# A change to a kernel

A Trainium2 kernel in raw Bass. Each change is traced through the code before it is run; then its result is given, and at the end why.

## The inputs

From the reference program:

~~~python
D_MODEL = 1024
BATCH = 1
SEQ = 512
DEPTH = 2
CHUNK = 64
N_A_LAYERS = DEPTH // 2
N_B_LAYERS = DEPTH - N_A_LAYERS
RET_HEADS = 8
RET_QK_DIM = D_MODEL // RET_HEADS
RET_V_DIM = 2 * RET_QK_DIM
RET_QK_WIDTH = RET_HEADS * RET_QK_DIM
RET_WIDTH = RET_HEADS * RET_V_DIM
RET_IN_WIDTH = 2 * RET_QK_WIDTH + 2 * RET_WIDTH
DIFF_HEADS = 8
DIFF_HEAD_DIM = D_MODEL // (2 * DIFF_HEADS)
DIFF_V_DIM = 2 * DIFF_HEAD_DIM
DIFF_QK_WIDTH = DIFF_HEADS * 2 * DIFF_HEAD_DIM
DIFF_WIDTH = DIFF_HEADS * DIFF_V_DIM
DIFF_IN_WIDTH = DIFF_QK_WIDTH + DIFF_WIDTH
KV_WIDTH = DIFF_QK_WIDTH + DIFF_WIDTH
ROPE_THETA = 10000.0
Q_BLOCK = 128
EPS = 1e-6
DEPTH_2 = 1
N_META = 16
D_FF = 2816
MLA_HEADS = 8
MLA_Q_RANK = 256
MLA_KV_RANK = 128
MLA_NOPE = 64
MLA_ROPE = 32
MLA_V = 64
GDN_HEADS = 8
GDN_DK = 64
GDN_DV = 64
CONV_K = 4
D_IN = sum(SPLITS)
GDN_CONV_CH = 2 * GDN_HEADS * GDN_DK + GDN_HEADS * GDN_DV
_drawn_inputs = setup_inputs
def setup_inputs(seed=0):
    out = dict(first_inputs(seed))
    for name, value in second_inputs(seed + 1).items():
        if name != "x":
            out[name + "_2"] = value
    return out
def setup_inputs(seed=0):
    import zlib
    import numpy as np
    out = dict(_drawn_inputs(seed))
    spreads = {}
    factors = {'kv_norm': 2.83,
     'lam_k1': 8.0,
     'lam_q2': 8.0,
     'sub_norm_b': 4.951,
     'ffn1_norm_2': 8.0,
     'mix_norm_2': 7.84,
     'q_norm_2': 8.0,
     'kv_norm_2': 23.967,
     'gdn_norm_2': 25.793,
     'ffn2_norm_2': 27.308,
     'final_norm_2': 8.171}
    for name, (base, spread) in spreads.items():
        noise = np.random.default_rng([zlib.crc32(name.encode()), seed]).standard_normal(out[name].shape)
        drawn = base * np.exp(spread * noise) if base else spread * noise
        out[name] = __import__('jax').numpy.asarray(drawn.astype(out[name].dtype))
    for name, factor in factors.items():
        out[name] = (out[name] * factor).astype(out[name].dtype)
    return out
~~~

## The kernel

This version passes the check below. Parts that the changes do not touch are left out, as marked.

~~~python
from contextlib import ExitStack
import numpy as np
import concourse.bass as bass
from concourse import mybir
F32 = mybir.dt.float32
F32R = mybir.dt.float32r
ALU = mybir.AluOpType
ACT = mybir.ActivationFunctionType
AX = mybir.AxisListType
P = 128
D = 1024
KC = D // P
SEQ = 512
META = 16
TOK = META + SEQ
HALF = TOK // 2
NT = SEQ // P
# ... lines 18 to 25 left out
MLA_NOPE, MLA_ROPE, MLA_V = 64, 32, 64
# ... lines 27 to 31 left out
UCOL = 256
UNIT = KC * UCOL
RAWS = 4
SPLITS = 3
# ... lines 36 to 60 left out
class Job:
    def __init__(self, units, at, fold=1, chunks=None, kc=KC, spread_after=None, ticks=None):
        self.units, self.fold, self.size, self.spread_after = units, fold, kc * UCOL, spread_after
        self.unit0, self.chunk0, self.tick0 = at
        self.end = (self.unit0 + units,
                    self.chunk0 + (2 * units // fold if chunks is None else chunks) + (spread_after is not None),
                    self.tick0 + (ticks or chunks or 2 * units))
def build(nc, A, out):
    ctx = ExitStack()
    with ctx:
# ... lines 71 to 76 stand in the diff
            at = ends[after] if over is None else starts[over]
            assert at + size <= LAST, (name, at + size - LAST)
            starts[name], ends[name] = at, at + size
            return nc.alloc_sbuf_tensor_at(name, list(shape), dt, offset=at)
        RES = place("residual", [P, KC, TOK], None)
        UH = place("u_hi", [P, KC, TOK], "residual", F32R)
        UL = place("u_lo", [P, KC, TOK], "u_hi", F32R)
        RAW = place("w_raw", [P, RAWS, UNIT], "u_lo")
        WH = place("w_hi", [P, SPLITS, UNIT], "w_raw", F32R)
        WL = place("w_lo", [P, RAWS, UNIT], None, F32R, over="w_raw")
# ... lines 87 to 90 left out
        SUMSQ = place("sumsq", [P, TOK], "ones")
        SQ = place("sq", [P, 2, TOK], "sumsq")
        TMP = place("tmp", [P, 2, TOK], "sq")
        SG = place("sg", [P, 2, TOK], "tmp")
        GAINS = place("gains", [P, P], "sg")
        GROW = place("gain_rows", [P, P], None, over="sumsq")
        STAT = place("stat", [P, 3, 8], "gains")
# ... lines 98 to 100 left out
        RSTD = place("rstd", [P, 8], "var_eps")
        MHALF = place("minus_half", [P, 8], "rstd")
# ... lines 103 to 116 left out
        X0 = place("x_rows", [P, NT, D], None, over="ret_v")
        M0 = place("meta_rows", [META, D], "x_rows")
# ... lines 119 to 133 left out
        RSUM = place("inv_sum", [P, 3, NT, 2], "exp_sum")
        COEF = place("coef", [P, 2], "inv_sum")
        SSQ = place("ssq", [P, NT], "coef")
# ... lines 137 to 212 left out
        PS = ctx.enter_context(nc.psum_tensor("ps", [P, 8, 512], F32))
        s_ident, s_ones, s_meta, s_gain0, s_gain, s_rope, s_w0, x_squared = [
# ... lines 215 to 217 left out
        rows_turned, rows_kept0, x_turned, x_kept = [
            sem(n) for n in ("rows_turned", "gains_kept", "x_turned", "x_kept")]
        raw_in = [sem(f"raw_in{i}") for i in range(RAWS)]
        hi_done, lo_done = sem("w_hi_done"), sem("w_lo_done")
        raw_half, hi_half, lo_half = sem("w_half_in"), sem("w_hi_half_done"), sem("w_lo_half_done")
# ... lines 223 to 230 left out
        t_done, uh_done, ul_done = sem("scaled_done"), sem("u_hi_done"), sem("u_lo_done")
# ... lines 232 to 295 left out
        j_ret_qk, j_ret_v, j_ret_gate = job(8), job(8), job(8, chunks=0)
# ... lines 297 to 315 left out
        for jb in (j_latent, j_delta):
# ... lines 317 to 368 left out
        SEQ_COLS, ALL_COLS, PLAIN = slice(META, TOK), slice(0, TOK), slice(0, SEQ)
# ... lines 370 to 386 left out
        def gain(name, k):
            return GAINS[:, gain_of[name] + k:gain_of[name] + k + 1]
# ... lines 389 to 455 left out
        FILL, FILL_BANKS, FILL_CHUNKS = 3 * KC, [6, 7], 2 * j_fill.units
# ... lines 457 to 542 left out
        def joined(ap, size, which):
            if len(ap.shape) == 2:
# ... lines 545 to 560 left out
        @block.sync
        def _(sp):
            sp.dma_start(IDENT[:, :], c_ident).then_inc(s_ident, 16)
            half = KC // 2 * UCOL
            for n, s in enumerate((raw_in[0], s_w0)):
                for t in range(2 * n, 2 * n + 2):
# ... lines 567 to 572 stand in the diff
                    if u == 0:
                        continue
                    if u >= RAWS:
                        sp.wait_ge(done, unit_ticks[u - RAWS])
                    if u == 1:
                        for a, landed in enumerate((raw_half, raw_in[u])):
                            sp.dma_start(RAW[:, u, a * UNIT // 2:(a + 1) * UNIT // 2].rearrange("p (c n) -> p c n", c=KC // 2),
                                         w_in_a[:, a * KC // 2:(a + 1) * KC // 2, UCOL:2 * UCOL]).then_inc(landed, 16)
                    else:
                        src(n // 4, n % 4, RAW[:, u % RAWS, :], raw_in[u % RAWS])
                    if u == 1:
# ... lines 584 to 589 stand in the diff
                                 w[:, :, bass.ds(4 * UCOL * i + (first + j * UCOL), UCOL)]).then_inc(s, 16)
                return f
            def folded(w, first, kc):
                def f(i, j, dst, s):
                    a = first + (j % 2) * kc
                    sp.dma_start(dst[:, 0:kc * UCOL].rearrange("p (c n) -> p c n", c=kc),
                                 w[:, a:a + kc, bass.ds(2 * UCOL * i + (j // 2) * UCOL, UCOL)]).then_inc(s, 16)
                return f
            load(j_ret_qk, cols(w_in_a, 0))
# ... lines 599 to 602 left out
            sp.wait_ge(yl_done, 2 * HEADS)
            sp.wait_ge(done, j_ret_out.end[2])
            sp.dma_start(DTAB[:, :, :], c_rope_diff).then_inc(s_rope, 16)
# ... lines 606 to 609 left out
            def pairs(w_gate, w_up, first):
                def f(i, j, dst, s):
                    w = (w_gate, w_up)[j % 2]
                    sp.dma_start(dst.rearrange("p (c n) -> p c n", c=KC),
                                 w[:, :, bass.ds(2 * UCOL * i + (first + (j // 2) * UCOL), UCOL)]).then_inc(s, 16)
                return f
            def down(w, first, kc):
                def f(i, j, dst, s):
                    sp.dma_start(dst[:, 0:kc * UCOL].rearrange("p (c n) -> p c n", c=kc),
# ... lines 619 to 628 left out
            def unit_dst(jb, n=0):
                u = jb.unit0 + n
                sp.wait_ge(done, unit_ticks[u - RAWS])
                return RAW[:, u % RAWS, :], raw_in[u % RAWS]
            gates_from = MLA_Q_RANK + MLA_KV_RANK + MLA_ROPE + 4 * GDN_WIDTH + 16
            def gate_unit(jb, n, gu):
                dst, s = unit_dst(jb, n)
                a = gates_from + gu % 2 * D + gu // 2 * UCOL
                sp.dma_start(dst.rearrange("p (c n) -> p c n", c=KC), w_in[:, :, a:a + UCOL]).then_inc(s, 16)
            def gate_kept(gate, semaphore, value):
                sp.wait_ge(semaphore, value)
                stage, _ = stage_of(gate)
                sp.dma_start(gate_store[gate], STAGE[stage][:, :]).then_inc(gate_stored[stage], 16)
# ... lines 642 to 646 left out
            for a, b, n in ((0, MLA_Q_RANK, MLA_KV_RANK + MLA_ROPE), (160, kr + 16, 16), (176, kr, 16),
                            (192, kr + MLA_ROPE + 3 * GDN_WIDTH, 64)):
                sp.dma_start(d3[:, :, a:a + n], w_in[:, :, b:b + n]).then_inc(s, 16)
            gate_unit(j_g1, 0, 1)
            dst, s = unit_dst(j_uq)
            for k in range(2):
                d3 = dst[:, 1024 * k:1024 * (k + 1)]
                for off, a, b, n in ((0, 0, 0, MLA_NOPE), (512, 0, MLA_NOPE, 32), (768, 0, MLA_NOPE + 16, 16),
                                     (768, 16, MLA_NOPE, 16)):
                    wide = MLA_NOPE if off == 0 else 32
                    sp.dma_start(d3[:, off:off + HEADS * wide].rearrange("p (h n) -> p h n", h=HEADS)[:, :, a:a + n],
                                 w_uq[:, k, :, b:b + n]).then_inc(s, 16)
            dst, s = unit_dst(j_ukv)
            for k in range(2):
                sp.dma_start(dst[:, 512 * k:512 * (k + 1)].rearrange("p (h n) -> p h n", h=HEADS),
                             w_ukv[:, :, MLA_NOPE * k:MLA_NOPE * (k + 1)]).then_inc(s, 16)
            sp.wait_ge(done, j_cq.tick0)
            sp.dma_start(MTAB[:, :, :], c_rope_mla).then_inc(s_rope, 16)
            sp.dma_start(CMASK[:, :], c_causal).then_inc(s_cmask, 16)
            sp.dma_start(ALROW[:, 0:8], A["a_log_2"]).then_inc(s_al, 16)
            sp.dma_start(ALROW[:, 8:16], A["dt_bias_2"]).then_inc(s_al, 16)
# ... lines 668 to 677 left out
            def gqkv_unit(n):
                dst, s = unit_dst(j_gqkv, n)
                sp.dma_start(dst.rearrange("p (c n) -> p c n", c=KC),
# ... lines 681 to 688 left out
            sp.wait_ge(kr_done, 4)
            sp.dma_start(TRI[:, :], c_tri).then_inc(s_tri, 16)
            first += 3 * GDN_WIDTH + 16
            def merge_unit(n):
                jb, w = ((j_latent, w_mla_o), (j_delta, w_gdn_o))[n // 2]
                dst, s = unit_dst(jb, n % 2)
                sp.dma_start(dst.rearrange("p (c n) -> p c n", c=4),
                             w[:, :, 2 * UCOL * (n % 2):2 * UCOL * (n % 2 + 1)]).then_inc(s, 16)
            for v in range(2):
                dst, s = unit_dst(j_fill, v)
                sp.dma_start(dst.rearrange("p (c n) -> p c n", c=KC),
# ... lines 700 to 709 left out
            for i, n in enumerate((2, 2, 5, 5)):
                sp.wait_ge(gate_stored[i], 16 * n)
            for q in range(2):
                for n in range(4):
                    if (q, n) == (1, 3):
                        for i in range(2):
                            sp.wait_ge(gate_stored[i], 16 * 3)
                    a = 4 * n + 2 * q
                    sp.dma_start(BACK[:, a:a + 2, :],
# ... lines 719 to 721 left out
            for t in range(NT):
                for a in range(2):
                    sp.wait_ge(row_half_done[a], t + 1)
                    sp.dma_start(out[0, P * t:P * (t + 1), 512 * a:512 * a + 512],
                                 OUTR[:, t, 512 * a:512 * a + 512]).then_inc(s_out, 16)
            sp.wait_ge(s_out, 32 * NT)
        @block.gpsimd
        def _(pool):
# ... lines 730 to 741 left out
            def lo_part(u, part, count):
                pool.wait_ge(hi_done, count)
                pool.tensor_tensor(WL[:, u % RAWS, part], RAW[:, u % RAWS, part], WH[:, u % SPLITS, part].bitcast(F32),
# ... lines 745 to 753 left out
            def root(name):
                n, cols = norms[name][:2]
                k, w = token_tiles(width_of(cols))
                pool.wait_ge(ms_done, n + 1)
                pool.tensor_tensor(STAT[0:w, 2, 0:k], STAT[0:w, 0, 0:k], MHALF[0:w, 0:k], ALU.pow).then_inc(root_done, 1)
            def residual_added(first):
                for k in range(1, KC):
                    pool.wait_ge(post_t, first + k + 1)
                    pool.tensor_tensor(RES[:, k, SEQ_COLS], RES[:, k, SEQ_COLS], TMP[:, k % 2, 0:SEQ],
# ... lines 763 to 773 stand in the diff
                lo(j_ret_gate.unit0 + h + 2)
                pool.wait_ge(ra_ve, h + 1)
                pool.tensor_tensor(RSTD[:, 0:NT], VEPS[:, 0:NT], MHALF[:, 0:NT], ALU.pow).then_inc(ra_rs, 1)
            split(j_ret_out)
            root("post0")
            residual_added(0)
            root("norm1")
# ... lines 781 to 792 left out
            root("post1")
            residual_added(KC)
            root("ffn1")
# ... lines 796 to 800 left out
            root("mix")
            for jb in (j_kvm, j_g1, j_uq):
                lo(jb.unit0)
            root("cq")
            lo(j_ukv.unit0)
            root("ckv")
# ... lines 807 to 867 left out
            root("ffn2")
# ... lines 869 to 871 left out
            root("final")
        @block.scalar
        def _(act):
            def hi_part(u, part, loaded):
                act.wait_ge(loaded, 16 * (u // RAWS + 1) + 16 * extra_loads(u))
                if u >= SPLITS:
                    act.wait_ge(done, unit_ticks[u - SPLITS])
                nc.scalar.activation(WH[:, u % SPLITS, part], RAW[:, u % RAWS, part], ACT.Copy).then_inc(hi_done, 1)
            def hi(u):
                if u < n_units:
                    hi_part(u, slice(0, size_of(u)), raw_in[u % RAWS])
            def next_hi(jb, i, j):
                u = jb.unit0 + 4 * i + j
                if u + 1 in seven_no and u not in seven_no:
                    return
                if u + 2 in seven_no:
                    first_rows_hi(u + 2)
                    last_rows_hi(u + 2)
                    summed_hi(u + 2)
                else:
                    hi(u + 2)
            def first_rows_hi(u):
                v = seven_no[u]
                a, b, half = u % RAWS, u % SPLITS, UNIT // 2
                act.wait_ge(done, unit_ticks[u - SPLITS])
                act.wait_ge(w_summed, 4 * v + 2)
                nc.scalar.activation(WH[:, b, 0:half], RAW[:, a, 0:half], ACT.Copy).then_inc(sum_hi, 1)
            def last_rows_hi(u):
                hi_part(u, slice(UNIT // 2, UNIT), raw_in[u % RAWS])
# ... lines 901 to 908 left out
            def square(src, q, width):
                if q >= 2:
                    act.wait_ge(sq_added, q - 1)
                nc.scalar.activation(halves(SQ[:, q % 2, 0:width]), src, ACT.Square).then_inc(sq_done, 1)
            def u_hi(name, k):
                cols = norms[name][1] if name != "norm1q" else SEQ_COLS
                nc.scalar.activation(UH[:, k, cols], RES[:, k, cols], ACT.Copy, scale=gain(name, k)).then_inc(uh_done, 1)
            def diagonal(name):
# ... lines 917 to 919 left out
                if n:
                    act.wait_ge(nb_done, n)
                for t in range(k):
                    last = nc.scalar.activation(DIAG[0:w, t * w:(t + 1) * w], IDENT[0:w, 0:w], ACT.Copy,
                                                scale=STAT[0:w, 2, t:t + 1])
                last.then_inc(diag_done, 1)
# ... lines 926 to 964 stand in the diff
                    wait(act, rope_done, 8 * i + max(2 * j + m - 1, 0))
                    nc.scalar.activation(SG[0:64, m, 0:SEQ], PS[64:128, 2 * slot, :], ACT.Copy).then_inc(shift_done, 1)
                    nc.scalar.activation(SG[64:128, m, 0:SEQ], PS[0:64, 2 * slot, :], ACT.Copy).then_inc(shift_done, 1)
            each(jb, body)
            jb = j_ret_v
            act.wait_ge(root_done, 1)
            def body(i, j):
                next_hi(jb, i, j)
                for m in range(2):
                    slot, uses = chunk_of(jb, i, j, m)
                    act.wait_ge(done, tick_of(jb, i, j, m))
                    for t in range(2):
                        last = nc.scalar.activation(V[:, NT * (4 * i + j) + 2 * m + t, :],
                                                    PS[:, 2 * slot, UCOL * t:UCOL * (t + 1)], ACT.Copy,
                                                    scale=STAT[:, 2, 2 * m + t:2 * m + t + 1])
# ... lines 980 to 984 left out
            for h in range(HEADS + 2):
# ... lines 986 to 988 left out
                if 1 <= h <= HEADS:
                    hi(j_ret_gate.unit0 + h + 1)
# ... lines 991 to 1004 left out
            def body(i, j):
                next_hi(jb, i, j)
                if j % 2:
                    for m in range(2):
# ... lines 1009 to 1012 left out
                        nc.scalar.activation(Y2[:, n, SEQ_COLS], acc(slot, SEQ), ACT.Copy,
                                             scale=gain("post0", n)).then_inc(ps_free[slot], 1)
            each(jb, body)
            def swap_quarters(jb, n0, scale):
                def body(i, j):
                    next_hi(jb, i, j)
                    for m in range(2):
# ... lines 1020 to 1022 left out
                        for a, b in ((0, 32), (32, 0), (64, 96), (96, 64)):
                            nc.scalar.activation(SG[a:a + 32, m, 0:SEQ], PS[b:b + 32, 2 * slot, :], ACT.Copy,
                                                 scale=scale).then_inc(shift_done, 1)
                each(jb, body)
            def keep_rows(jb, dst):
                def body(i, j):
                    next_hi(jb, i, j)
# ... lines 1030 to 1036 left out
                    for m in range(2):
                        slot, uses = chunk_of(jb, i, j, m)
                        act.wait_ge(done, tick_of(jb, i, j, m))
                        for t in range(2):
                            bank, c = row_half(jb, i, j, slot, t)
                            last = nc.scalar.activation(dst[:, 2 * m + t, UCOL * (4 * i + j):UCOL * (4 * i + j + 1)],
                                                        PS[:, bank, c:c + UCOL], ACT.Copy,
                                                        scale=STAT[:, 2, 2 * m + t:2 * m + t + 1])
# ... lines 1045 to 1057 left out
            for s in range(ITEMS + HEAD_LAG):
# ... lines 1059 to 1068 left out
                if s in (0, 9, 17, 25):
                    hi(j_diff_gate.unit0 + s // 8 + 2)
# ... lines 1071 to 1083 left out
                if s >= 7 and (s - 7) % NT == 0 and (s - 7) // NT < HEADS:
# ... lines 1085 to 1088 left out
                    for b in range(NT):
                        nc.scalar.activation(DSQ[:, b, :], PS[:, 6 + h % 2, P * b:P * (b + 1)], ACT.Square,
                                             scale=RSUM[:, h % 3, b, 0:1], accum_out=SSQ[:, b:b + 1]).then_inc(da_sq, 1)
                if s >= 5 and (s - 5) % NT == 0 and (s - 5) // NT < HEADS:
# ... lines 1093 to 1096 left out
                    nc.scalar.activation(GTANH[c % 2][:, :], GATE3[c % 3], ACT.Tanh, scale=0.5).then_inc(gate_tanh, 1)
# ... lines 1098 to 1102 left out
            def body(i, j):
                next_hi(jb, i, j)
                for m in range(2):
# ... lines 1106 to 1109 left out
                    nc.scalar.activation(Y2[:, n, SEQ_COLS], acc(slot, SEQ), ACT.Copy,
                                         scale=gain("post1", n)).then_inc(ps_free[slot], 1)
            each(jb, body)
            def ffn_act(name, number, after):
# ... lines 1114 to 1168 left out
                for part, (jg, jd) in enumerate(ffns[name]):
# ... lines 1170 to 1177 left out
                    def body(i, j):
                        if part == 0 and j < 2:
# ... lines 1180 to 1184 left out
                            nc.scalar.activation(UH[:, rows, cols], UN[:, rows, 0:width], ACT.Copy).then_inc(mix_hi, 1)
                        else:
                            next_hi(jd, i, j)
                        if part == len(FFN_PARTS) - 1:
                            for m in range(2):
# ... lines 1190 to 1192 left out
                                if after == "final":
                                    nc.scalar.activation(FN[:, k, :], RES[:, k, cols], ACT.Copy,
                                                         scale=gain(after, k)).then_inc(f_done, 1)
# ... lines 1196 to 1219 left out
            for name, dst, count in (("cq", CQH, 2), ("ckv", CKH, 1)):
                width = width_of(norms[name][1])
                diagonal(name)
                for k in range(count):
                    act.wait_ge(t_done, applied[name] - applied["cq"] + k + 1)
                    nc.scalar.activation(dst[:, k, :], TMP[:, k % 2, 0:width], ACT.Copy).then_inc(uh_done, 1)
                hi(j_ukv.unit0 if name == "cq" else j_gm.unit0)
            scale = float(MLA_NOPE + MLA_ROPE) ** -0.5
            for n in range(4):
# ... lines 1229 to 1232 left out
                nc.scalar.activation(QC[0:64, 2 * n + 1, :], PS[64:128, 2 * slot, :], ACT.Copy,
                                     scale=scale).then_inc(ps_free[slot], 1)
# ... lines 1235 to 1251 left out
            for s in range(HEADS * NT + MLA_LAG):
                if s < HEADS * NT:
# ... lines 1254 to 1259 left out
                    src = PS[:, k, 0:n] if n <= 512 else PS[:, k:k + 2, 0:HALF]
# ... lines 1261 to 1288 left out
            nc.scalar.activation(BETA[:, :, :], BA[:, :, 0:8], ACT.Exp, scale=-1.0).then_inc(g_act, 1)
# ... lines 1290 to 1322 left out
            for t in range(NT + 1):
# ... lines 1324 to 1340 left out
                while t < NT and next_unit < min(FILLED[t, "inv"] // 2 + 3, j_fill.units + 2):
                    hi(j_fill.unit0 + next_unit)
                    next_unit += 1
                if t == NT:
                    assert next_unit == j_fill.units + 2
                    hi(j_delta.unit0)
# ... lines 1347 to 1370 left out
            hi(j_delta.unit0 + 1)
# ... lines 1372 to 1378 left out
            hi(j_wout.unit0)
            for n in range(4):
# ... lines 1381 to 1383 left out
                if n == 1:
                    hi(j_wout.unit0 + 1)
            for j in range(j_wout.units):
                next_hi(j_wout, 0, j)
# ... lines 1388 to 1395 left out
            for t in range(NT):
                slot = row_slots[t]
                act.wait_ge(done, at_rows[2] + t + 1)
                nc.scalar.activation(OUTR[:, t, 0:512], PS[:, 2 * slot, :], ACT.Copy,
                                     scale=STAT[:, 2, t:t + 1]).then_inc(row_half_done[0], 1)
        @block.vector
        def _(dve):
# ... lines 1403 to 1411 left out
            def rstd(name):
                n, cols, _, _, features = norms[name]
                k, w = token_tiles(width_of(cols))
                sums = sums_at
                if name == "norm0":
                    dve.wait_ge(x_squared, NT)
                    sums = STAT[:, 0, :]
                else:
                    dve.wait_ge(ns_done, n)
                nc.vector.tensor_scalar(STAT[0:w, 0, 0:k], sums[0:w, 0:k], 1.0 / features, EPS, ALU.mult,
                                        ALU.add).then_inc(ms_done, 1)
# ... lines 1423 to 1436 left out
            def u_lo(name, k):
                cols = norms[name][1] if name != "norm1q" else SEQ_COLS
                dve.wait_ge(uh_done, applied[name] + k + 1)
                nc.vector.scalar_tensor_tensor(out=UL[:, k, cols], in0=RES[:, k, cols], scalar=gain(name, k),
                                               in1=UH[:, k, cols].bitcast(F32), op0=ALU.mult,
                                               op1=ALU.subtract).then_inc(ul_done, 1)
            def post(name, first, after):
                rstd(name)
                dve.wait_ge(nb_done, norms[name][0] + 1)
                for k in range(KC + 2):
                    if k < KC:
                        if k >= 2:
                            dve.wait_ge(res_done, first + k - 1)
                        nc.vector.tensor_tensor(TMP[:, k % 2, 0:SEQ], Y2[:, k, SEQ_COLS], spread_over(name),
                                                ALU.mult).then_inc(post_t, 1)
                    if k == 0:
                        dve.wait_ge(post_t, first + 1)
                        nc.vector.tensor_tensor(RES[:, 0, SEQ_COLS], RES[:, 0, SEQ_COLS], TMP[:, 0, 0:SEQ],
# ... lines 1455 to 1457 left out
                cols, q0 = norms[after][1], norms[after][3]
                for k in range(KC):
                    add_square(q0 + k, k == 0, width_of(cols))
                rstd(after)
                keep_rstd(after)
                dve.wait_ge(rb_done, {"norm1": 2, "ffn1": 3}[after])
# ... lines 1464 to 1472 stand in the diff
            nc.vector.tensor_copy(RES[:, :, 0:META], PS[:, 5, 0:KC * META].rearrange("p (k n) -> p k n", k=KC)).then_inc(rows_kept0, 1)
            dve.wait_ge(rows_kept0, 3)
            keep_rstd("norm0")
            dve.wait_ge(s_rope, 16)
            scale_rope(TAB, 1)
            jb = j_ret_qk
# ... lines 1479 to 1560 left out
            def rotate(jb, r0, tab, dst, scale):
                sh0 = 32 + 4 * (r0 - 16)
                def body(i, j):
                    for m in range(2):
# ... lines 1565 to 1570 left out
                        nc.vector.scalar_tensor_tensor(out=TMP[:, m, 0:SEQ], in0=acc(slot, SEQ), scalar=scale,
# ... lines 1572 to 1598 left out
            for s in range(ITEMS + HEAD_LAG):
# ... lines 1600 to 1624 left out
                if s in lo_steps:
                    u, q = lo_steps[s]
                    part = slice(q * UNIT // 4, (q + 1) * UNIT // 4)
# ... lines 1628 to 1678 left out
            def w_sums(u):
# ... lines 1680 to 1686 left out
                dve.wait_ge(raw_in[a], 16 * (u // RAWS + 1) + 16 * extra_loads(u))
# ... lines 1688 to 1860 left out
            for m in range(2):
                slot, _ = chunk_of(j_cq, 0, 0, m)
                dve.wait_ge(done, tick_of(j_cq, 0, 0, m))
                nc.vector.tensor_tensor(CQF[:, m, :], acc(slot, SEQ), RSTDB[:, SEQ_COLS], ALU.mult).then_inc(ps_free[slot], 1)
# ... lines 1865 to 1881 left out
            def normed(name, x, hi, lo, count, between):
# ... lines 1883 to 1899 left out
                for k in range(count):
                    dve.wait_ge(uh_done, a + k + 1)
# ... lines 1902 to 1909 left out
            scale = float(MLA_NOPE + MLA_ROPE) ** -0.5
# ... lines 1911 to 2018 left out
            def keep_fills(upto):
                for c in range(fills_kept[0], upto):
                    dve.wait_ge(done, fill_tick(c))
                    src = PS[:, FILL_BANKS[c % 2], :]
# ... lines 2023 to 2229 left out
            for k in range(KC):
                slot, uses = chunk_of(j_wout, 0, k // 2, k % 2)
                dve.wait_ge(done, tick_of(j_wout, 0, k // 2, k % 2))
                nc.vector.tensor_tensor(RES[:, k, SEQ_COLS], RES[:, k, SEQ_COLS], acc(slot, SEQ), ALU.add).then_inc(
# ... lines 2234 to 2239 left out
            rstd("ffn2")
# ... lines 2241 to 2243 left out
            rstd("final")
# ... lines 2245 to 2251 left out
        def _(pe):
            def mm(o, a, b, start=True, stop=True, **kw):
                return nc.tensor.matmul(o, a, b, start=start, stop=stop, **kw)
            def turn(o, x, n):
                return nc.tensor.transpose(o, x, IDENT[0:n, 0:n])
            def project(jb, xh, xl, cols, kc=KC, k_ready=None, after=None, last_k=None, units=None, second=None, between=None, at_chunk=None,
                        warm=None):
                width = width_of(cols)
                parts = [cols] if width <= 512 else [slice(0, HALF), slice(HALF, TOK)]
                def body(i, j):
                    n = 4 * i + j
                    u = jb.unit0 + n
                    f = j % jb.fold
                    slots = [chunk_of(jb, i, j, m) for m in range(2)]
# ... lines 2266 to 2272 stand in the diff
                    if n == 1 and second is not None:
                        second()
                    if n == 1 and after not in (None, "norm0", "norm1") and jb.spread_after is None:
                        norm_sums(after)
                    if n == 0 and last_k is not None:
                        order = [(m, k) for m in range(2) for k in range(kc - 1)] + [(m, kc - 1) for m in range(2)]
                    else:
                        order = [(m, k) for m in range(2) for k in range(kc)]
                    by_parts = n == 0 and k_ready is not None and k_ready[0] is ul_done
                    if by_parts:
                        for k in range(kc):
                            for high in (True, False):
                                for m in range(2):
# ... lines 2286 to 2290 left out
                                    if m == 0:
                                        pe.wait_ge(uh_done if high else ul_done, k_ready[1] + k + 1)
                                    wcols = slice(k * UCOL + m * P, k * UCOL + (m + 1) * P)
                                    for w, b, x in ((WH, u % SPLITS, xh), (WL, u % RAWS, xh)) if high else ((WH, u % SPLITS, xl),):
                                        for a, part in enumerate(parts):
                                            o = PS[:, 2 * slot + a, 0:part.stop - part.start]
                                            last = mm(o, w[:, b, wcols], x[:, k, part], start=high and k == 0 and w is WH,
# ... lines 2298 to 2301 left out
                    for m, k in order:
                        slot, uses = slots[m]
                        if between is not None and (m, k) == (1, 0):
                            between()
                        if after == "norm0" and (n, m, k) == (1, 1, 0):
# ... lines 2307 to 2311 left out
                        if f == 0 and k == 0:
                            slot_free(pe, slot, uses)
                            if at_chunk is not None:
                                at_chunk(2 * n + m, slot)
                        if n == 0 and last_k is not None and (m, k) == (0, kc - 1):
# ... lines 2317 to 2319 left out
                        if k_ready is not None and m == 0:
                            pe.wait_ge(k_ready[0], k_ready[1] + kx + 1)
                        first, final = kx == 0, f == jb.fold - 1 and k == kc - 1
                        for w, b, x, pss in ((WH, u % SPLITS, xh, 0), (WH, u % SPLITS, xl, 1), (WL, u % RAWS, xh, 2)):
# ... lines 2324 to 2329 left out
                        if n == 1 and m == 0 and after is not None:
                            if jb.spread_after is not None and k == kc - 2:
                                slot_free(pe, *spread_chunk(jb))
                                norm_sums(after)
                            if jb.spread_after is not None and k == kc - 1:
                                keep_clock(2 * spread_chunk(jb)[0], 9)
# ... lines 2336 to 2343 left out
            def project_rows(jb, xh, xl, col0):
                def body(i, j):
                    n = 4 * i + j
                    u = jb.unit0 + n
                    hi, lo = u % SPLITS, u % RAWS
                    pe.wait_ge(lo_done, u + 2)
                    by_chunk = jb is j_kv_v and n == jb.units - 1
# ... lines 2351 to 2357 left out
                    for m, t, k in order:
# ... lines 2359 to 2365 left out
                        mm(o, xh[:, k, c], WH[:, hi, w], start=k == 0, stop=False)
                        mm(o, xh[:, k, c], WL[:, lo, w], start=False, stop=False)
                        last = mm(o, xl[:, k, c], WH[:, hi, w], start=False, stop=k == KC - 1)
# ... lines 2369 to 2373 left out
            def gate_step(jb, c, k, banks, before):
# ... lines 2375 to 2382 left out
                mm(o, WH[:, u % SPLITS, w], UH[:, k, SEQ_COLS], start=k == 0, stop=False)
                mm(o, WH[:, u % SPLITS, w], UL[:, k, SEQ_COLS], start=False, stop=False)
                last = mm(o, WL[:, u % RAWS, w], UH[:, k, SEQ_COLS], start=False, stop=k == KC - 1)
                if k == KC - 1:
                    last.then_inc(done, 1)
            def keep_clock(bank, count):
                for _ in range(count):
                    mm(PS[:, bank, 0:P], ONES[:, :], IDENT[:, :])
            def norm_sums(name):
                n, cols, squares, before, _ = norms[name]
                k, w = token_tiles(width_of(cols))
                src = SUMSQ[:, :]
                if not squares:
                    pe.wait_ge(ckv_squared, 1)
                    src = SG[:, 1, :]
                else:
                    pe.wait_ge(sq_added, before + squares)
                for t in range(k):
                    last = mm(sums_at[0:w, t:t + 1], src[:, t * w:(t + 1) * w], ONES[:, 0:1])
# ... lines 2402 to 2413 left out
            def late_rows():
                pe.wait_ge(s_gain, 16 * (len(GAIN_ROWS) + len(other_rows(A))))
                turn(PS[:, 7, 0:N_ROWS], GROW[0:N_ROWS, :], N_ROWS).then_inc(rows_turned, 1)
                pe.wait_ge(s_meta, 16)
                for k in range(KC):
                    last = turn(PS[:, 5, k * META:(k + 1) * META], M0[:, k * P:(k + 1) * P], META)
                last.then_inc(rows_turned, 1)
            pe.wait_ge(s_ident, 16)
            pe.wait_ge(s_ones, 1)
            pe.wait_ge(s_gain0, 16)
            turn(PS[:, 0, 0:KC], GROW[0:KC, :], KC).then_inc(rows_turned, 1)
            for t in range(NT):
                pe.wait_ge(s_x[t], 16)
# ... lines 2427 to 2438 stand in the diff
                pe.wait_ge(ps_free[s], len([c for c in range(j_ret_v.end[1]) if c % SLOTS == s]))
            pe.wait_ge(rope_done, 2 * HEADS)
            def ret_turned(n):
                pe.wait_ge(ra_on, n // 2 + 1)
                if n:
                    pe.wait_ge(ra_e, n)
                for t in range(NT):
                    last = turn(PS[:, 7, P * t:P * (t + 1)], ON[n // 2 % 2][:, t, P * (n % 2):P * (n % 2 + 1)], P)
                last.then_inc(ra_t, 1)
            for h in range(HEADS + 1):
                if h < HEADS:
                    if h == 1:
                        keep_clock(7, 8)
# ... lines 2452 to 2482 left out
            keep_clock(idle_bank, 5)
            norm_sums("post0")
            keep_clock(idle_bank, 10)
            norm_spread("post0")
            keep_clock(idle_bank, 12)
            project(j_kv_k, UH, UL, SEQ_COLS, k_ready=(ul_done, applied["norm1"]), after="norm1", warm=(idle_bank, 15))
# ... lines 2489 to 2492 left out
            project_rows(j_kv_v, UH, UL, META)
            project(j_diff_q, UH, UL, SEQ_COLS, k_ready=(ul_done, applied["norm1q"]))
            pe.wait_ge(s_rows, 3)
            def head_turned(g):
                pe.wait_ge(da_wt, turn_no["head", g])
                pe.wait_ge(da_on, g + 1)
                for c in range(NT):
                    last = turn(PS[:, DIFF_TURN_BANK, P * c:P * (c + 1)], DON[:, g % 2, c, :], P)
                last.then_inc(da_t, 1)
            keep_clock(7, 18)
# ... lines 2503 to 2505 left out
            for s in range(ITEMS + NT):
# ... lines 2507 to 2521 left out
                if ("item", s - 2) in turn_no:
# ... lines 2523 to 2527 left out
                    for c in range(g % NT + 1):
                        last = turn(PS[:, DIFF_TURN_BANK, P * c:P * (c + 1)], DW[:, g % 2, P * c:P * (c + 1)], P)
# ... lines 2530 to 2545 left out
            def last_head():
                head_turned(HEADS - 1)
                keep_clock(7, 11)
            project(j_diff_out, DYH, DYL, PLAIN, k_ready=(yl_done, 16), last_k=last_head)
            idle_bank = next(b for b in (3, 5, 7) if b not in spread_banks["post1"])
            keep_clock(idle_bank, 5)
            norm_sums("post1")
            keep_clock(idle_bank, 10)
            norm_spread("post1")
            keep_clock(idle_bank, 12)
            def seven(name, number, jb, n, cols):
# ... lines 2557 to 2559 left out
                a, b, e = u % RAWS, u % SPLITS, v % 2
# ... lines 2561 to 2563 left out
                def own(row, col):
                    def at_k(k):
                        c = slice((k4 * row + k) * UCOL + P * col, (k4 * row + k) * UCOL + P * (col + 1))
                        return WH[:, b, c], WL[:, a, c]
# ... lines 2568 to 2573 left out
                def plain(k0, part):
                    return lambda k: (UH[:, k0 + k, part], UL[:, k0 + k, part])
# ... lines 2576 to 2581 left out
                for name in ORDER:
                    if name == "p1":
# ... lines 2584 to 2588 left out
                        if u in first_sevens or u - 1 in first_sevens:
                            for bank in (y, w):
                                mm(PS[:, bank, 0:half], WH[:, b, 0:P], UH[:, 0, low])
# ... lines 2592 to 3011 left out
GAIN_ROWS = [("pre_norm", 0), ("post_norm", 0), ("kv_norm", None), ("pre_norm", 1), ("post_norm", 1),
             ("ffn1_norm_2", 0), ("mix_norm_2", 0), ("ffn2_norm_2", 0), ("final_norm_2", None)]
SUB_ROW, GDN_ROW, QN_ROW, KVN_ROW, CONV_ROW = 72, 73, 74, 76, 77
N_ROWS = 125
def other_rows(A):
    return [(SUB_ROW, A["sub_norm_b"]), (GDN_ROW, A["gdn_norm_2"]),
            (QN_ROW, A["q_norm_2"].rearrange("a (c p) -> (a c) p", p=P)), (KVN_ROW, A["kv_norm_2"]),
            (CONV_ROW, A["conv_w_2"][0].rearrange("t (c p) -> (t c) p", p=P))]
def kernel(**inputs):
# ... lines 3021 to 3023 left out
    arrays, A = {}, {}
    for name in INPUTS:
        a = np.ascontiguousarray(inputs[name])
        arrays[f"in_{name}"] = a
        A[name] = nc.dram_tensor(f"in_{name}", a.shape, mybir.dt.from_np(a.dtype), kind="ExternalInput").ap()
# ... lines 3029 to 3032 left out
~~~

## The check

Each version is built for the chip and then run in the instruction-level simulator with its race detector on. The run must end, and the outputs must be finite and agree with the reference within bounds. A version can fail by a data race, a semaphore race, a deadlock, NaN or inf, wrong values, a read of memory that it has not written, or a refusal by the build. The simulator fills memory that was never written with NaN and refuses most reads of bytes that still belong to an earlier tile.

## Change 1, to the kernel above

~~~diff
--- before.py
+++ after.py
@@ -71,6 +71,7 @@
         def sem(name):
             return ctx.enter_context(nc.semaphore(name))
         FIRST, LAST = 16512, 229344
+        X_BANKS = [0, 2, 1, 3, 4, 5, 6, 7]
         ends, starts = {None: FIRST}, {}
         def place(name, shape, after, dt=F32, over=None):
             size = (int(np.prod(shape[1:])) * 4 + 31) // 32 * 32
@@ -567,6 +568,15 @@
                     sp.dma_start(X0[:, t, :], A["x"][0][P * t:P * (t + 1), :]).then_inc(s_x[t], 16)
                 sp.dma_start(RAW[:, 0, n * half:(n + 1) * half].rearrange("p (c n) -> p c n", c=KC // 2),
                              w_in_a[:, n * KC // 2:(n + 1) * KC // 2, 0:UCOL]).then_inc(s, 16)
+            def late_loads():
+                for g in range(1, len(GAIN_ROWS)):
+                    name, row = GAIN_ROWS[g]
+                    src = A[name] if row is None else A[name][row]
+                    sp.dma_start(GROW[g * KC:(g + 1) * KC, :], src.rearrange("(c p) -> c p", p=P)).then_inc(s_gain, 16)
+                for row, src in other_rows(A):
+                    sp.dma_start(GROW[row:row + src.shape[0], 0:src.shape[1]], src).then_inc(s_gain, 16)
+                sp.dma_start(GROW[GDN_ROW:GDN_ROW + 1, 64:128], A["gdn_norm_2"]).then_inc(s_gain, 16)
+                sp.dma_start(M0[:, :], A["meta_tokens_2"]).then_inc(s_meta, 16)
             def load(jb, src):
                 for n in range(jb.units):
                     u = jb.unit0 + n
@@ -584,6 +594,8 @@
                         sp.dma_start(TAB[:, :, :], c_rope_ret).then_inc(s_rope, 16)
                         for n, name in enumerate(("lam_q1", "lam_q2", "lam_k1", "lam_k2")):
                             sp.dma_start(LAMV[:, n, :], A[name]).then_inc(s_lamv, 16)
+                    if u == RAWS - 1:
+                        late_loads()
             def cols(w, first):
                 def f(i, j, dst, s):
                     sp.dma_start(dst.rearrange("p (c n) -> p c n", c=KC),
@@ -763,11 +775,11 @@
                                        ALU.add).then_inc(res_done, 1)
             lo_part(0, slice(0, UNIT // 2), 1)
             lo_part(0, slice(UNIT // 2, UNIT), 2)
-            root("norm0")
             pool.wait_ge(hi_half, 1)
             pool.tensor_tensor(WL[:, 1, 0:UNIT // 2], RAW[:, 1, 0:UNIT // 2], WH[:, 1, 0:UNIT // 2].bitcast(F32),
                                ALU.subtract).then_inc(lo_half, 1)
             lo_part(1, slice(UNIT // 2, UNIT), 3)
+            root("norm0")
             split(j_ret_qk)
             split(j_ret_v)
             for h in range(HEADS):
@@ -926,39 +938,38 @@
             def squares_after(name, k):
                 cols, q0 = norms[name][1], norms[name][3]
                 square(RES[:, k, cols], q0 + k, width_of(cols))
-            def gain_row(g):
-                name, row = GAIN_ROWS[g]
-                src = A[name] if row is None else A[name][row]
-                act.dma_start(GROW[g * KC:(g + 1) * KC, :], src.rearrange("(c p) -> c p", p=P)).then_inc(
-                    s_gain if g else s_gain0, 16)
-            gain_row(0)
-            for t in range(NT):
+            def row_squares(t):
                 act.wait_ge(s_x[t], 16)
                 if t:
                     act.wait_ge(x_squared, t)
                 nc.scalar.activation(XSQ[:, :], X0[:, t, :], ACT.Square, accum_out=STAT[:, 0, t:t + 1]).then_inc(x_squared, 1)
+            def first_u_hi(k):
+                act.wait_ge(x_turned, k + 1)
+                nc.scalar.activation(UH[:, k, SEQ_COLS], PS[:, X_BANKS[k], :], ACT.Copy, scale=gain("norm0", k)).then_inc(uh_done, 1)
+            act.dma_start(GROW[0:KC, :], A[GAIN_ROWS[0][0]][GAIN_ROWS[0][1]].rearrange("(c p) -> c p", p=P)).then_inc(s_gain0, 16)
+            row_squares(0)
+            row_squares(1)
+            hi_part(0, slice(0, UNIT // 2), raw_in[0])
+            row_squares(2)
             act.wait_ge(rows_kept0, 1)
-            for k in range(KC):
+            first_u_hi(0)
+            first_u_hi(1)
+            hi_part(0, slice(UNIT // 2, UNIT), s_w0)
+            for k in range(2, KC):
                 act.wait_ge(x_turned, k + 1)
-                nc.scalar.activation(RES[:, k, SEQ_COLS], PS[:, k, :], ACT.Copy).then_inc(x_kept, 1)
-                nc.scalar.activation(UH[:, k, SEQ_COLS], PS[:, k, :], ACT.Copy, scale=gain("norm0", k)).then_inc(uh_done, 1)
-                if k == 0:
-                    hi_part(0, slice(0, UNIT // 2), raw_in[0])
-                if k == 3:
-                    hi_part(0, slice(UNIT // 2, UNIT), s_w0)
+                nc.scalar.activation(RES[:, k, SEQ_COLS], PS[:, X_BANKS[k], :], ACT.Copy)
+                first_u_hi(k)
+                if k == 4:
+                    act.wait_ge(raw_half, 16)
+                    nc.scalar.activation(WH[:, 1, 0:UNIT // 2], RAW[:, 1, 0:UNIT // 2], ACT.Copy).then_inc(hi_half, 1)
+            hi_part(1, slice(UNIT // 2, UNIT), raw_in[1])
+            row_squares(3)
+            hi(j_ret_qk.unit0 + 2)
             diagonal("norm0")
-            for g in range(1, len(GAIN_ROWS)):
-                gain_row(g)
-            for row, src in other_rows(A):
-                act.dma_start(GROW[row:row + src.shape[0], 0:src.shape[1]], src).then_inc(s_gain, 16)
-            act.dma_start(GROW[GDN_ROW:GDN_ROW + 1, 64:128], A["gdn_norm_2"]).then_inc(s_gain, 16)
-            act.dma_start(M0[:, :], A["meta_tokens_2"]).then_inc(s_meta, 16)
-            act.wait_ge(raw_half, 16)
-            nc.scalar.activation(WH[:, 1, 0:UNIT // 2], RAW[:, 1, 0:UNIT // 2], ACT.Copy).then_inc(hi_half, 1)
-            hi_part(1, slice(UNIT // 2, UNIT), raw_in[1])
             jb = j_ret_qk
             def body(i, j):
-                next_hi(jb, i, j)
+                if (i, j) != (0, 0):
+                    next_hi(jb, i, j)
                 for m in range(2):
                     slot, uses = chunk_of(jb, i, j, m)
                     act.wait_ge(done, tick_of(jb, i, j, m))
@@ -1464,9 +1475,13 @@
             dve.wait_ge(rows_turned, 1)
             nc.vector.tensor_copy(GAINS[:, 0:KC], PS[:, 0, 0:KC]).then_inc(rows_kept0, 1)
             dve.wait_ge(rows_kept0, 1)
-            rstd("norm0")
+            for k in range(2):
+                dve.wait_ge(x_turned, k + 1)
+                nc.vector.tensor_copy(RES[:, k, SEQ_COLS], PS[:, X_BANKS[k], :]).then_inc(x_kept, 1)
+            dve.wait_ge(x_kept, 2)
             for k in range(KC):
                 u_lo("norm0", k)
+            rstd("norm0")
             dve.wait_ge(rows_turned, 2)
             nc.vector.tensor_copy(GAINS[:, KC:N_ROWS], PS[:, 7, KC:N_ROWS]).then_inc(rows_kept0, 1)
             dve.wait_ge(rows_turned, 3)
@@ -2266,7 +2281,6 @@
                     if warm is not None and n == 2:
                         keep_clock(*warm)
                     if u == 1:
-                        keep_clock(3, 11)
                         pe.wait_ge(lo_half, 1)
                     elif u:
                         pe.wait_ge(lo_done, u + 2)
@@ -2427,12 +2441,14 @@
                 for k in list(range(1, KC)) + [0] if t == 0 else range(KC):
                     if t == 0 and k == 0:
                         pe.wait_ge(rows_kept0, 1)
-                    last = turn(PS[:, k, t * P:(t + 1) * P], X0[:, t, k * P:(k + 1) * P], P)
+                    last = turn(PS[:, X_BANKS[k], t * P:(t + 1) * P], X0[:, t, k * P:(k + 1) * P], P)
                     if t == NT - 1:
                         last.then_inc(x_turned, 1)
             pe.wait_ge(uh_done, 1)
-            keep_clock(0, 9)
-            pe.wait_ge(uh_done, 3)
+            pe.wait_ge(x_kept, 1)
+            keep_clock(0, 4)
+            pe.wait_ge(uh_done, 2)
+            pe.wait_ge(x_kept, 2)
             project(j_ret_qk, UH, UL, SEQ_COLS, k_ready=(ul_done, 0), after="norm0")
             project_rows(j_ret_v, UH, UL, META)
             for s in range(SLOTS):
~~~

### Trace

1. Diff in order:
   - `X_BANKS = [0, 2, 1, 3, 4, 5, 6, 7]` maps token-transpose block k to a PSUM bank.
   - SP gains `late_loads()` (GROW rows 8 up, M0; `s_gain`, `s_meta`), called after unit `RAWS - 1`.
   - Pool moves `root("norm0")` behind unit 1's lo parts.
   - ACT interleaves `row_squares`, `first_u_hi` and the `hi_part` calls, runs `hi(2)` early, drops the late DMAs, and copies RES only for k = 2..7.
   - DVE copies RES for k = 0, 1 with `x_kept`, and moves `rstd("norm0")` behind `u_lo`.
   - PE drops `keep_clock(3, 11)`, maps the transposes through X_BANKS, and waits on `x_kept` 1 and 2 and `uh_done` 2.

2. Is the bank map a permutation, and does bank 0 stay safe? Banks 0, 2, 1, 3 to 7 each appear once. The gain transpose fills `PS[:, 0, 0:KC]`. At t = 0 PE runs k = 1..7 on banks 2, 1, 3, 4, 5, 6, 7, then waits `rows_kept0` 1 before k = 0 writes bank 0. DVE's GAINS copy raises that count, so the map closes.

3. Do ACT and DVE find the right block? At t = 3 each transpose increments `x_turned`, k = 0 to 7 in order. `first_u_hi(1)` waits 2 and reads bank 2; DVE's copy for k = 1 does the same. For k = 7 both ACT reads follow `x_turned` 8 and use bank 7. All four transposes of a block precede its count on PE, and the skill page on TensorE says matmuls complete in program order.

4. Does PE overwrite a bank still being read? `keep_clock(0, 4)` writes bank 0 after `uh_done` 1 (ACT read) and `x_kept` 1 (DVE read). Unit 0 uses slots 0 and 1, banks 0 and 2, holding k = 0 and 1. It begins after `uh_done` 2 and `x_kept` 2. The old wait of 3 covered banks 0, 1, 2; block 2 now sits in bank 1, which a 512-wide chunk does not touch. Unit 0's k loop waits `uh_done` and `ul_done` up to 8, so every block has been read before unit 1 and before `late_rows` writes banks 5 and 7.

5. Can the two readers of one bank be a fault? `first_u_hi(0)` reads `PS[:, 0, :]` on ACT and the new `tensor_copy` reads the same bank on DVE. ACT waits `rows_kept0` 1 and `x_turned` 1; DVE waits the same two. Nothing orders the reads, and the same holds for bank 2. The skill page on PSUM names ScalarE read with VectorE read on one bank and quadrant as a collision on silicon. No bytes are written by either, so it is not a data race in the read/write sense. Whether the check's detector reports two reads is not decided by any printed line. This stays an open risk.

6. Is RES complete before `u_lo`? For k = 0 and 1 DVE writes it and waits `x_kept` 2 itself. For k = 2..7 ACT copies RES, then issues `first_u_hi(k)` with `uh_done`. `u_lo` waits `uh_done` k + 1. The RES copy no longer increments, but ACT is strict FIFO per the same page, and the increment comes from the next ACT compute instruction; the old `u_lo` likewise had only `uh_done` in its wait. Printed lines contain no other wait on `x_kept`; it now ends at 2, and an unseen wait for more cannot be judged.

7. Weight counts. ACT increments `hi_done` for unit 0 first half (1), unit 0 second half (2), unit 1 second half (3), `hi(2)` (4). The unit 1 first half goes to `hi_half`. Pool asks for 1, 2, `hi_half` 1, 3. `hi(2)` has u = 2 < SPLITS, so it needs no `done` wait and uses WH slot 2. The body skips `next_hi` only at (0, 0), which would have been unit 2; (0, 1) gives unit 3, with a `done` wait. No unit is doubled or lost.

8. Could the moved root form a cycle? ACT finishes eight `uh_done`, unit 1's halves, `row_squares(3)` and `hi(2)`, then `diagonal` waits for the root. DVE needs `uh_done` 8 and then `x_squared` 4 for `rstd`, giving `ms_done` 1. Pool reaches the root after `hi_done` 3. PE supplies `x_turned` without needing the root. ACT's `hi(2)` needs only the SP load of unit 2, which has no `done` wait. The chain ends, so no deadlock.

9. Statistics: `row_squares(3)` writes `STAT[:, 0, 3:4]` and raises `x_squared` to 4; each call waits the previous value before reusing XSQ. `rstd` waits 4, so all four columns are written. X0 lies over `ret_v`, whose first V writes on ACT come after the whole qk job.

10. The late loads. `s_gain` receives 8 gain rows, 5 other rows and 1 GDN half row: 14 × 16 = 224. PE waits `16 * (9 + 5)` = 224. `s_meta` receives 16. SP calls the function at u = 3, before the first `done` wait at u = 4, so PE's late rows cannot starve. Rows 8 up do not meet the early transpose of `GROW[0:KC, :]`. Does an earlier user of M0's bytes lose its order? M0 follows `x_rows`; the placement of XSQ is in left-out lines, so no overlap can be shown.

11. Removing `keep_clock(3, 11)` takes away dummy writes of bank 3 only; no wait goes with it, and `lo_half` stays. The DVE copies are fp32 PSUM to SBUF, legal operands. The early `hi_part(0, ...)` still waits `raw_in[0]` or `s_w0`.

12. Weighing: the counts meet their waits, and values follow the same arithmetic. The riskiest new access is the paired ACT and DVE read of banks 0 and 2; against later writes it is closed by `pe.wait_ge(x_kept, 1)` and `pe.wait_ge(x_kept, 2)` beside the `uh_done` waits. Read against read remains unordered and would be reported as a bank conflict if counted. With no write in the pair, the forecast leans to a pass.

Verdict before the run: it passes the check (chance of passing: 64 in 100).

### Result

The version failed with a data race.

~~~text
PsumBankConflict: PSUM bank conflict (core 0): Activation READ(ps) and the earlier DVE READ(ps) both use PSUM bank 0, partitions 0-31, and nothing orders them: the earlier instruction is DVE instruction #2 and engine Activation is only synchronized with DVE instructions through #1.
Prior Instruction I-3693 : DVE TensorCopy wait:S[x_turned]>=1 out=[dt.float32@residual_49_set+16:[[4224, 128], [1, 512]]] in=[dt.float32@ps_set:[[4096, 128], [1, 512]]]  update:S[x_kept]++1
Current Instruction I-1069 : ACT Activation wait:S[x_turned]>=1 out=[dt.float32r@u_hi_50_set+16:[[4224, 128], [1, 512]]] in=[dt.float32@ps_set:[[4096, 128], [1, 512]], 0, dt.float32@gains_63_set:[[128, 128], [1, 1]], 0] func=ActivationFunctionType.Copy  update:S[u_hi_done]++1
~~~

## Trying a fix

Step 5 found this fault: DVE instruction #2 and ACT's `first_u_hi(0)` both read bank 0 after `x_turned` 1, unordered. Bank 2 has the same slip. ACT must wait `x_kept` k + 1; DVE's copies await nothing from ACT.

~~~diff
--- before.py
+++ after.py
@@ -946,4 +946,6 @@
             def first_u_hi(k):
                 act.wait_ge(x_turned, k + 1)
+                if k < 2:
+                    act.wait_ge(x_kept, k + 1)
                 nc.scalar.activation(UH[:, k, SEQ_COLS], PS[:, X_BANKS[k], :], ACT.Copy, scale=gain("norm0", k)).then_inc(uh_done, 1)
             act.dma_start(GROW[0:KC, :], A[GAIN_ROWS[0][0]][GAIN_ROWS[0][1]].rearrange("(c p) -> c p", p=P)).then_inc(s_gain0, 16)
~~~

ACT reads banks 0 and 2 only after the DVE copies that raise `x_kept` to 1 and 2. Those copies wait only for PE and DVE itself, so no cycle arises, and the second increment follows the first on DVE. Blocks 2 to 7 are read by ACT alone. The remaining risk is a fault hidden behind the first, such as an overlap of `XSQ`, placed in left-out lines, with data now live earlier. A pass is likely. Chance of passing: 83 in 100.

The patched version passed the check.

The run confirms the cure: ACT's reads of banks 0 and 2 now follow DVE's copies; the patched version was not run on a chip. Bank 2, never named in a message, was not tested alone. The overlap of the two reads is given up, and PE's two `x_kept` waits become redundant behind its `uh_done` waits. DVE could instead wait `uh_done` k + 1 before each copy; that form was not run. The `XSQ` risk was a guess at left-out lines.

## Why change 1 failed

The rule that decides is in the skill page on PSUM: two engines must not be in the same bank and quadrant together, reads against reads included. Before the change ACT did both reads of each block itself, on one queue. The hazard is real on the chip too: the page reports PSUM_COLLISION and mostly wrong data for colliding ScalarE and VectorE reads.

The trace in hindsight. Step 5 had the exact pair and the page's collision, then set them aside with "it is not a data race in the read/write sense" and "Whether the check's detector reports two reads is not decided by any printed line". The printed check does not name bank conflicts, but it runs a race detector and the page counts reads against reads as a collision, so the unordered pair should have turned the forecast to a failure. Step 12 repeated the error: "With no write in the pair, the forecast leans to a pass"; its `x_kept` waits on PE protect only against PE's later writes.

Step 6 called ScalarE FIFO "per the same page" right after a step citing the PSUM page, which does say ScalarE queues are strict FIFO. But FIFO order alone is not completion of the RES copy, for which no increment of its own remains; what covers it is the `uh_done` increment of the next ACT compute instruction, as step 6 says. The patched version keeps that uncounted copy for k = 2 to 7 with `uh_done` from the next ACT instruction, and the simulator accepted it; that settles nothing for the chip.

To carry over. When a change moves one of two accesses of a PSUM bank to another engine, check that a semaphore orders the two against each other; a shared wait on the PE producer does not order them, and two unordered accesses by different engines in one bank and quadrant count as a conflict, even when both are reads.
